# A change to a kernel

A Trainium2 kernel in Tile. Each change is traced through the code before it is run; then its result is given, and at the end why.

## The inputs

From the reference program:

~~~python
D_MODEL = 1024
BATCH = 1
SEQ = 256
DEPTH = 2
N_A_LAYERS = (DEPTH + 1) // 2
N_C_LAYERS = DEPTH // 2
D_FF = 4 * D_MODEL
EPS = 1e-6
NEG = -1e30
CONV_WIDTH = D_MODEL // 2
CONV_GROUPS = 8
CONV_K = 3
MLA_HEADS = 8
MLA_NOPE = 64
MLA_ROPE = 32
MLA_V = 64
MLA_KV_RANK = 256
MLA_Q_RANK = 3 * MLA_KV_RANK
ROPE_THETA = 10000.0
MLA_Q_BLOCK = 128
A_IN = 3 * CONV_WIDTH + MLA_Q_RANK + MLA_KV_RANK + MLA_ROPE
A_MIX = CONV_WIDTH + MLA_HEADS * MLA_V
NSA_HEADS = 16
NSA_GROUPS = 4
NSA_REP = NSA_HEADS // NSA_GROUPS
NSA_DH = 64
CMP_LEN = 32
CMP_STRIDE = 16
SLC_LEN = 64
N_SEL = 16
WINDOW = 512
NSA_Q_BLOCK = 32
FORCE_BONUS = 1e4
KV_W = NSA_GROUPS * NSA_DH
C_MIX = NSA_HEADS * NSA_DH
C_IN = C_MIX + 6 * KV_W + 3 * NSA_HEADS
kernel_name = "hybrid_shortconv_mla_nsa_trunk"
_drawn_inputs = setup_inputs
def setup_inputs(seed: int = 0) -> dict:
    key = jax.random.key(seed)
    ks = jax.random.split(key, 24)
    nA, nC, D = N_A_LAYERS, N_C_LAYERS, D_MODEL
    gain = lambda k, shape: 1.0 + _normal(k, shape, 0.05)
    return {
        "x": _normal(ks[0], (BATCH, SEQ, D), 1.0),
        "norm_mix_pre": gain(ks[1], (DEPTH, D)),
        "norm_mix_post": gain(ks[2], (DEPTH, D)),
        "norm_mlp_pre": gain(ks[3], (DEPTH, D)),
        "norm_mlp_post": gain(ks[4], (DEPTH, D)),
        "mlp_w1": _normal(ks[5], (DEPTH, D, D_FF), D ** -0.5),
        "mlp_w2": _normal(ks[6], (DEPTH, D_FF, D), D_FF ** -0.5),
        "a_w_in": _normal(ks[7], (nA, D, A_IN), D ** -0.5),
        "a_conv_w": _normal(ks[8], (nA, CONV_K, CONV_WIDTH), CONV_K ** -0.5),
        "a_q_norm": gain(ks[9], (nA, MLA_Q_RANK)),
        "a_w_q_up": _normal(ks[10], (nA, MLA_Q_RANK, MLA_HEADS * (MLA_NOPE + MLA_ROPE)), MLA_Q_RANK ** -0.5),
        "a_kv_norm": gain(ks[11], (nA, MLA_KV_RANK)),
        "a_w_kv_up": _normal(ks[12], (nA, MLA_KV_RANK, MLA_HEADS * (MLA_NOPE + MLA_V)), MLA_KV_RANK ** -0.5),
        "a_w_out": _normal(ks[13], (nA, A_MIX, D), A_MIX ** -0.5),
        "c_w_in": _normal(ks[14], (nC, D, C_IN), D ** -0.5),
        "c_cmp_pe_k": _normal(ks[15], (nC, CMP_LEN, NSA_DH), 0.1),
        "c_cmp_w1_k": _normal(ks[16], (nC, CMP_LEN, NSA_DH, NSA_DH), (CMP_LEN * NSA_DH) ** -0.5),
        "c_cmp_w2_k": _normal(ks[17], (nC, NSA_DH, NSA_DH), NSA_DH ** -0.5),
        "c_cmp_pe_v": _normal(ks[18], (nC, CMP_LEN, NSA_DH), 0.1),
        "c_cmp_w1_v": _normal(ks[19], (nC, CMP_LEN, NSA_DH, NSA_DH), (CMP_LEN * NSA_DH) ** -0.5),
        "c_cmp_w2_v": _normal(ks[20], (nC, NSA_DH, NSA_DH), NSA_DH ** -0.5),
        "c_w_out": _normal(ks[21], (nC, C_MIX, D), C_MIX ** -0.5),
    }
def setup_inputs(seed=0):
    import zlib
    import numpy as np
    out = dict(_drawn_inputs(seed))
    spreads = {}
    factors = {'a_q_norm': 7.798, 'a_kv_norm': 4.996, 'c_cmp_pe_k': 8.0}
    for name, (base, spread) in spreads.items():
        noise = np.random.default_rng([zlib.crc32(name.encode()), seed]).standard_normal(out[name].shape)
        drawn = base * np.exp(spread * noise) if base else spread * noise
        out[name] = __import__('jax').numpy.asarray(drawn.astype(out[name].dtype))
    for name, factor in factors.items():
        out[name] = (out[name] * factor).astype(out[name].dtype)
    return out
~~~

## The kernel

This version passes the check below. Parts that the changes do not touch are left out, as marked.

~~~python
import heapq
from contextlib import ExitStack
import numpy as np
import concourse.bass as bass
import concourse.tile as tile
from concourse import mybir
from concourse._compat import with_exitstack
F32 = mybir.dt.float32
F32R = mybir.dt.float32r
AF = mybir.ActivationFunctionType
OP = mybir.AluOpType
AX = mybir.AxisListType
PSUM = bass.MemoryType.PSUM
P = 128
S = 256
D = 1024
EPS = 1e-6
NEG = -1e30
BIG = 3e38
A_HEADS = 8
C_HEADS = 16
GRP = 4
# ... lines 23 to 27 left out
class Trunk:
    def __init__(self, ctx, tc, A, out):
        self.tc, self.nc, self.A, self.out = tc, tc.nc, A, out
        self.cp = ctx.enter_context(tc.tile_pool(name="consts", bufs=1))
        self.mp = ctx.enter_context(tc.tile_pool(name="main", bufs=1))
        self.wp = ctx.enter_context(tc.tile_pool(name="weights", bufs=1))
        self.pa = ctx.enter_context(tc.tile_pool(name="acc", bufs=2, space=PSUM))
        self.pt = ctx.enter_context(tc.tile_pool(name="trp", bufs=2, space=PSUM))
        self.pool_no = 0
        self.clk, self.pend, self.seq, self.busy = 0.0, [], 0, False
# ... lines 38 to 48 left out
    def defer(self, ns, fn):
        heapq.heappush(self.pend, (self.clk + ns, self.seq, fn))
        self.seq += 1
    def rxof(self, rx, t):
        self.need(lambda: rx[t] is not None)
        return rx[t]
# ... lines 55 to 60 left out
    def mm(self, ps, a, b, start, stop, passes=1):
        self.nc.tensor.matmul(ps, a, b, start=start, stop=stop)
        n = 1
        for d in b.shape[1:]:
            n *= d
        self.tick(passes * max(25.0, n / 2.4 + 2.5))
    def tr(self, dst, src):
        self.nc.tensor.transpose(dst, src, self.ident)
        self.tick(109.0)
    def tr_r(self, dst, src):
        self.nc.tensor.transpose(dst.bitcast(F32R), src, self.ident_r)
        self.tick(56.0)
    def mm3(self, ps, x, w, start, stop):
        (xh, xl), (wh, wl) = x, w
        self.mm(ps, xh, wh, start, False)
        self.mm(ps, xh, wl, False, False)
        self.mm(ps, xl, wh, False, stop)
# ... lines 78 to 80 left out
    def small(self, w, tag, bufs=4):
        return self.mp.tile([P, w], F32, name=tag, tag=tag, bufs=bufs)
    def scratch(self, tag):
        return self.mp.tile([P, 512], F32, name=tag, tag=tag, bufs={"sq": 1, "pst": 2}[tag])
    def trp(self):
        return self.pt.tile([P, 4, P], F32, name="tr", tag="tr", bufs=2)
    def rstd_of(self, ms, eps, name):
        nc = self.nc
        r = self.mp.tile([P, 1], F32, name=name, tag="rstd", bufs=8)
        e = self.small(1, "mse")
        if isinstance(ms, tuple):
            nc.vector.tensor_scalar(e, ms[0], ms[1], eps, OP.add, OP.add)
        else:
            nc.vector.tensor_scalar(e, ms, eps, None, OP.add)
        nc.gpsimd.tensor_tensor(r, e, self.mhalf, op=OP.pow)
        return r
    def open_extra(self):
        self.xs = ExitStack()
        self.xp = self.xs.enter_context(self.pool("extra", side="right"))
    def close_extra(self):
        self.xs.close()
    def chunk(self, ap, k, n, pool_hi=False, extra=False):
        nc = self.nc
        raw = self.wp.tile([P, 1024], F32, name="raw", tag="raw", bufs=4)[:, :k * n]
        nc.sync.dma_start(raw, ap)
        pool, tag, bufs = (self.xp, "x", XB) if extra else (self.wp, "w", WB)
        hi = pool.tile([P, 1024], F32R, name=tag + "hi", tag=tag + "hi", bufs=bufs)[:, :k * n]
        lo = pool.tile([P, 1024], F32R, name=tag + "lo", tag=tag + "lo", bufs=bufs)[:, :k * n]
        m = k * n // 2
        for i in range(2):
            sl = slice(i * m, (i + 1) * m)
            if pool_hi:
                nc.gpsimd.tensor_scalar(hi[:, sl], raw[:, sl], 1.0, 1.0, OP.mult, OP.mult)
            else:
                nc.scalar.activation(hi[:, sl], raw[:, sl], AF.Copy)
            nc.vector.tensor_tensor(lo[:, sl], raw[:, sl], hi[:, sl].bitcast(F32), op=OP.subtract)
        return hi.rearrange("p (k n) -> p k n", k=k), lo.rearrange("p (k n) -> p k n", k=k)
    def acc(self, i):
        return self.pa.tile([P, 512], F32, name=f"acc{i % 2}", tag=f"acc{i % 2}", bufs=2)
    def xslice(self, x, t, kt):
        self.need(lambda: x[t][kt // 4] is not None)
        h, l = x[t][kt // 4]
        return h[:, kt % 4, :], l[:, kt % 4, :]
    def kstep(self, ps, x, t, kt, w, i, first, last):
        self.mm3(ps, self.xslice(x, t, kt), (w[0][:, i, :], w[1][:, i, :]), first, last)
    def chunks(self, wname, j, cs, k, n, pool_hi=False, extra=0):
        return [self.chunk(self.A[wname][j, c], k, n, pool_hi, i < extra) for i, c in enumerate(cs)]
    def group(self, x, wname, j, nkt, n, epi, side, k=2, order=(0, 1), cs=None, major="t"):
        for _ in self.group_steps(x, wname, j, nkt, n, epi, side, k, order, cs, major):
            pass
    def group_steps(self, x, wname, j, nkt, n, epi, side, k=2, order=(0, 1), cs=None, major="t"):
        if cs is None:
            cs = self.chunks(wname, j, range(nkt // k), k, n)
        ps = {}
        if major == "t":
            seq = [(t, kt) for t in order for kt in range(nkt)]
        else:
            seq = [(t, c * k + i) for c in range(nkt // k) for t in order for i in range(k)]
        for t, kt in seq:
            if t not in ps:
                ps[t] = self.acc(side)[:, :n]
            self.kstep(ps[t], x, t, kt, cs[kt // k], kt % k, kt == 0, kt == nkt - 1)
            if kt == nkt - 1:
                epi(t, ps[t])
            yield
    def xt_tile(self, part):
        return self.mp.tile([P, 4, P], F32R, name="xt" + part, tag="xt" + part, bufs=4)
    def split_scaled(self, parts):
        with self.tc.high_priority():
            self.split_scaled_(parts)
    def split_scaled_(self, parts):
        nc = self.nc
        for hi, lo, src, gcol in parts:
# ... lines 154 to 168 stand in the diff
        for i in range(2):
            self.nc.scalar.activation(self.scratch("sq"), self.X[t][:, i * 512:(i + 1) * 512], AF.Square,
                                      scale=1.0 / 32.0, accum_out=ms[:, i:i + 1])
        return self.rstd_of((ms[:, 0:1], ms[:, 1:2]), EPS, "rx")
    def square_sum(self, ms, i, src):
        with self.tc.high_priority():
            self.nc.scalar.activation(self.scratch("sq"), src, AF.Square, scale=1.0 / 32.0, accum_out=ms[:, i:i + 1])
    def finish(self, *a):
        with self.tc.high_priority():
            self.finish_(*a)
    def finish_(self, t, accs, ms, gp, idx, x, rx):
        nc = self.nc
        r = self.rstd_of((ms[:, 0:1], ms[:, 1:2]), EPS, "rp")
        for i in range(2):
            sl = slice(i * 512, (i + 1) * 512)
            tmp = self.scratch("pst")
            nc.vector.scalar_tensor_tensor(tmp, accs[i], r, gp[:, sl], OP.mult, OP.mult)
            nc.vector.tensor_tensor(self.X[t][:, sl], self.X[t][:, sl], tmp, op=OP.add)
            if idx == 4:
# ... lines 188 to 194 stand in the diff
            self.defer(5500.0, norm)
    def gain_post(self, i):
        g = self.mp.tile([P, D], F32, name="gpost", tag="gpost", bufs=1)
        self.nc.sync.dma_start(g, self.A["gpost"][i:i + 1, :].to_broadcast([P, D]))
        return g
    def two_sided(self, x, wname, nkt, fin, k=2, tail=4, head=None, ahead=None):
        W = self.A[wname]
        ps = [[None, None], [None, None]]
        begun = set()
        if head is not None:
# ... lines 205 to 208 left out
        def steps(c, cg, t, w):
            if ps[cg][t] is None:
                ps[cg][t] = self.acc(cg)
            for i in range(k):
                kt = c * k + i
                self.kstep(ps[cg][t], x, t, kt, w, i, (cg, t) not in begun, kt == nkt - 1)
                begun.add((cg, t))
        body = (nkt - tail) // k
        for c in range(body):
            for cg in range(2):
                if cg == 0 and c < done:
                    continue
                w = self.chunk(W[cg, c], k, 512)
                for t in range(2):
                    steps(c, cg, t, w)
        cs = [(c, cg, self.chunk(W[cg, c], k, 512)) for cg in range(2) for c in range(body, nkt // k)]
        if ahead is not None:
            ahead()
        for t in range(2):
            ms = self.small(2, "ms")
            for c, cg, w in cs:
# ... lines 230 to 233 left out
    def w1_ahead(self, layer):
        self.open_extra()
        self.ahead = self.chunks(f"w1_{layer}", 0, range(4), 2, 512, extra=XB)
    def mlp(self, layer, x, rx, fin):
        nc, A = self.nc, self.A
        with self.pool("hid") as hp:
            gp = self.gain_post(2 * layer + 1)
            hid = [[None] * 8 for _ in range(2)]
            def epi_for(j):
                def epi(t, ps):
                    r = hp.tile([P, 512], F32, name="hr", tag="hr", bufs=2)
                    nc.scalar.activation(r, ps, AF.Relu, scale=self.rxof(rx, t))
                    s = hp.tile([P, 512], F32, name="hs", tag="hs", bufs=3)
                    nc.vector.tensor_tensor(s, r, r, op=OP.mult)
                    def later():
                        pt = self.trp()
                        for i in range(4):
                            self.tr(pt[:, i, :], s[:, i * P:(i + 1) * P])
                        h = hp.tile([P, 4, P], F32R, name=f"hh{t}_{j}")
                        l = hp.tile([P, 4, P], F32R, name=f"hl{t}_{j}")
                        nc.scalar.activation(h, pt, AF.Copy)
                        nc.vector.tensor_tensor(l, pt, h.bitcast(F32), op=OP.subtract)
                        hid[t][j] = (h, l)
                    self.defer(3500.0, later)
                return epi
            self.group(x, f"w1_{layer}", 0, 8, 512, epi_for(0), 0, cs=self.ahead)
            self.close_extra()
            for j in range(1, 8):
                self.group(x, f"w1_{layer}", j, 8, 512, epi_for(j), j)
            def ahead():
                self.open_extra()
                self.ahead = self.chunks("c_in", 0, range(4), 2, 512, extra=XB)
            self.two_sided(hid, f"w2_{layer}", 32, lambda t, accs, ms: fin(t, accs, ms, gp),
                           ahead=ahead if layer == 0 else None)
    def mixer_a(self, x, rx, fin):
        nc, A = self.nc, self.A
        with ExitStack() as st:
            lp = st.enter_context(self.pool("la"))
            pp = st.enter_context(self.pool("laps", space=PSUM))
            qs = [lp.tile([P, A_HEADS, 96], F32, name=f"qs{t}") for t in range(2)]
            ks = [lp.tile([P, A_HEADS, 96], F32, name=f"ks{t}") for t in range(2)]
            vs = [lp.tile([P, A_HEADS, 64], F32, name=f"vs{t}") for t in range(2)]
            krr = [lp.tile([P, 32], F32, name=f"krr{t}") for t in range(2)]
            kin = [lp.tile([P, 32], F32, name=f"kin{t}") for t in range(2)]
            gcs = [lp.tile([P, 512], F32, name=f"gcs{t}") for t in range(2)]
            gbs = [lp.tile([P, 512], F32, name=f"gbs{t}") for t in range(2)]
            rope_t = lp.tile([P, 2, 2, 16], F32, name="rope")
            mask = lp.tile([P, 256], F32, name="mask")
            uT = lp.tile([P, 4, 2 + S], F32, name="uT")
            cT = [[None, None], [None, None]]
# ... lines 284 to 323 stand in the diff
                def heads_t(src, dst, j, t, name):
                    def fn():
                        pt = self.trp()
                        for i in range(4):
                            self.tr(pt[:96, i, :], src[t][:, 4 * j + i, :])
                        d = dst[:, 4 * j:4 * j + 4, t * P:(t + 1) * P]
                        if t == 0:
                            nc.scalar.activation(d, pt[:96], AF.Copy)
                        else:
                            nc.vector.tensor_copy(d, pt[:96])
                        ready[name, j, t] = True
                    return fn
                def epi_q(j):
                    def epi(t, ps):
                        q4 = qs[t][:, 4 * j:4 * j + 4, :]
                        p4 = ps.rearrange("p (h d) -> p h d", h=4)
                        qr = lp.tile([P, 128], F32, name="qr", tag="qr", bufs=2).rearrange("p (h d) -> p h d", h=4)
                        nc.scalar.activation(qr, p4[:, :, 64:96], AF.Copy, scale=rq[t])
                        nc.scalar.activation(q4[:, :, 0:64], p4[:, :, 0:64], AF.Copy, scale=rq[t])
                        self.rope(q4[:, :, 64:96], qr, rope_t[:, t], 4)
                        self.defer(3500.0, heads_t(qs, qT, j, t, "q"))
                    return epi
# ... lines 346 to 367 stand in the diff
            mla = [[ap.tile([P, 4, P], F32R, name=f"ml{c}{t}") for c in "hl"] for t in range(2)]
# ... lines 369 to 385 stand in the diff
                self.defer(3400.0, lambda: head_t(h, pr))
            def head_t(h, pr):
                ptp = self.trp()
                self.tr(ptp[:, 0, :], pr[0])
                self.tr(ptp[:, 1, :], pr[1][:, 0:128])
                self.tr(ptp[:, 2, :], pr[1][:, 128:256])
                psb = ap.tile([P, 384], F32, name="psb", tag="psb", bufs=2)
                nc.vector.tensor_copy(psb.rearrange("p (a b) -> p a b", a=3), ptp[:, 0:3, :])
                self.defer(1200.0, lambda: head_pv(h, psb))
            def head_pv(h, psb):
                if h % 2 == 0:
                    yps[0] = pp.tile([P, 512], F32, name="yp", tag="yp", bufs=1)[:, :256]
                y = yps[0]
                o = y[64 * (h % 2):64 * (h % 2) + 64, :]
                self.mm(o, vs[0][:, h, :], psb[:, 0:256], True, False, 4)
                self.mm(o[:, 128:256], vs[1][:, h, :], psb[:, 256:384], False, True, 4)
                if h % 2 == 1:
                    for t in range(2):
                        mh, ml = mla[t]
                        nc.scalar.activation(mh[:, h // 2, :], y[:, t * P:(t + 1) * P], AF.Copy)
                        nc.vector.tensor_tensor(ml[:, h // 2, :], y[:, t * P:(t + 1) * P],
                                                mh[:, h // 2, :].bitcast(F32), op=OP.subtract)
                if h == A_HEADS - 1:
# ... lines 409 to 416 stand in the diff
                def later():
                    pt = self.trp()
                    for i in range(4):
                        self.tr(pt[:, i, :], u[:, i * P:(i + 1) * P])
                    nc.scalar.activation(uT[:, :, 2 + t * P:2 + (t + 1) * P], pt, AF.Copy)
                self.defer(1500.0, later)
            self.group(x, "a_in", 2, 8, 512, epi_hv, 0)
            def epi_gb(t, ps):
                nc.scalar.activation(gbs[t], ps, AF.Copy, scale=self.rxof(rx, t))
                cv = ap.tile([P, 4, P], F32, name="cv", tag="cv", bufs=2)
                for i in range(4):
                    w = self.cols[:, 40 + 3 * i:43 + 3 * i]
# ... lines 429 to 431 left out
                    nc.vector.scalar_tensor_tensor(a, u[1], w[:, 1:2], a, OP.mult, OP.add)
                    nc.vector.scalar_tensor_tensor(a, u[2], w[:, 2:3], a, OP.mult, OP.add)
                def later():
# ... lines 435 to 437 left out
                    for i in range(4):
                        self.tr(pt[:, i, :], gbs[t][:, i * P:(i + 1) * P])
                    nc.vector.tensor_tensor(cv, pt, cv, op=OP.mult)
                    nc.scalar.activation(mh, cv, AF.Copy)
                    nc.vector.tensor_tensor(ml, cv, mh.bitcast(F32), op=OP.subtract)
                    mixT[t][1] = (mh, ml)
                self.defer(1500.0, later)
            self.group(x, "a_in", 3, 8, 512, epi_gb, 1)
            gp = self.gain_post(0)
            self.two_sided(mixT, "a_out", 8, lambda t, accs, ms: fin(t, accs, ms, gp), ahead=lambda: self.w1_ahead(0))
    def rope(self, dst, src, tab, h):
# ... lines 449 to 452 left out
        x1, x2 = src[:, :, 0:16], src[:, :, 16:32]
# ... lines 454 to 458 left out
        nc.vector.tensor_tensor(dst[:, :, 16:32], dst[:, :, 16:32], a[:, :, 16:32], op=OP.add)
    def compress_blocks(self, pool, pp, z, tok, t):
        nc = self.nc
        pt = self.trp()
        for g in range(GRP):
            self.tr(pt[:, g, :], tok[:, g, :])
        nc.scalar.activation(z[0:64, 0:4, t * P:(t + 1) * P], pt[0:64], AF.Copy)
        lo = max(t * P - 1, 0)
        nc.vector.tensor_copy(z[64:128, 0:4, lo:(t + 1) * P - 1], pt[64:128, :, 1 - t:])
    def compress(self, pool, pp, z, w1, name, hout):
        nc = self.nc
        ph = pp.tile([P, 512], F32, name="sc", tag="sc", bufs=2)
        for i in range(16):
            self.mm(ph[0:64, 0:75], w1[:, i, :], z[:, :, 2 * i:2 * i + 225:16], i == 0, i == 15, 4)
# ... lines 473 to 475 left out
        nc.vector.tensor_scalar(xx, ph[0:64, 0:60], b, None, OP.add)
        y = pool.tile([64, 60], F32, name=name + "y")
        nc.vector.tensor_tensor(y, xx, xx, op=OP.mult)
        nc.vector.tensor_scalar(y, y, 0.044715, 1.0, OP.mult, OP.add)
        nc.vector.tensor_tensor(y, y, xx, op=OP.mult)
        nc.scalar.activation(y, y, AF.Exp, scale=-2.0 * 0.7978845608028654)
        nc.vector.tensor_scalar(y, y, 1.0, None, OP.add)
        nc.vector.reciprocal(y, y)
        hout(xx.rearrange("p (g n) -> p g n", g=GRP), y.rearrange("p (g n) -> p g n", g=GRP))
    def mixer_c(self, x, rx, fin):
        nc, A = self.nc, self.A
        with ExitStack() as st:
            lp = st.enter_context(self.pool("ca"))
            pp = st.enter_context(self.pool("caps", space=PSUM))
            cbias = lp.tile([P, 2, C_HEADS, 16], F32, name="cbias")
            has = lp.tile([P, 2], F32, name="has")
# ... lines 492 to 501 left out
            qT = [[lp.tile([P, 4, P], F32R, name=f"qT{t}{j}") for j in range(4)] for t in range(2)]
# ... lines 503 to 505 left out
            def rq_of(t):
                if rq[t] is None:
                    rq[t] = self.mp.tile([P, 1], F32, name=f"rq8{t}")
                    nc.vector.tensor_scalar(rq[t], self.rxof(rx, t), 0.125, None, OP.mult)
                return rq[t]
            with self.pool("cmp") as kp:
# ... lines 512 to 517 left out
                hv = kp.tile([64, GRP, 3, 16], F32, name="hv")
                nc.gpsimd.memset(hv, 0.0)
                left = [0]
                def epi_c(t, ps):
                    src = ps.rearrange("p (b d) -> p b d", b=8)[:, :, None, :].to_broadcast([P, 8, 2, 64])
                    nc.scalar.activation(tok[t].rearrange("p b (c d) -> p b c d", c=2), src, AF.Copy, scale=self.rxof(rx, t))
                    for i in range(2):
                        def fn(i=i):
                            self.compress_blocks(kp, pp, z[i], tok[t][:, 4 * i:4 * i + 4, :], t)
                            if t == 1:
                                self.defer(1500.0, lambda: fold(i))
                        self.defer(2200.0 + 700.0 * i, fn)
# ... lines 530 to 542 left out
                    ph = pp.tile([P, 512], F32, name="sc", tag="sc", bufs=2)
# ... lines 544 to 549 left out
                def last_v():
                    ph = pp.tile([P, 512], F32, name="sc", tag="sc", bufs=2)
# ... lines 552 to 554 left out
                    for par in range(2):
                        dst = vcs.rearrange("p (a b) d -> p a b d", b=2)[:, :, par, 64 * par:64 * par + 64]
                        src = ph[0:48, 0:256].rearrange("p (a b d) -> p a b d", a=2, b=2)[:, :, par, :]
# ... lines 558 to 560 left out
                def epi_k(t, ps):
# ... lines 562 to 577 left out
                    for i, (src, dst) in enumerate(((h, kTh), (l, kTl))):
                        for br in range(2):
                            self.defer(2200.0 + 1200.0 * i + 600.0 * br,
                                       lambda src=src, dst=dst, br=br: later(src, dst, br))
                def epi_v(br):
# ... lines 583 to 601 left out
                cs = self.ahead
# ... lines 603 to 617 left out
            def epi_q(j):
                def epi(t, ps):
                    q8 = qp.tile([P, 8, P], F32R, name="q8", tag="q8", bufs=1)
                    p8 = ps.rearrange("p (h d) -> p h d", h=8)
                    r = rq_of(t)
                    nc.scalar.activation(q8[:, :, 0:64], p8, AF.Copy, scale=r)
                    nc.vector.scalar_tensor_tensor(q8[:, :, 64:128], p8, r, q8[:, :, 0:64].bitcast(F32),
                                                   OP.mult, OP.subtract)
                    def later(i):
                        pt = self.trp()
                        for r in range(4):
                            self.tr_r(pt[:, r, :], q8[:, 4 * i + r, :])
                        nc.scalar.activation(qT[t][2 * j + i], pt, AF.Copy)
                        got.add((2 * j + i, t))
                    for i in range(2):
                        self.defer(1800.0 + 600.0 * i, lambda i=i: later(i))
                return epi
# ... lines 635 to 638 left out
            def out_steps():
                cs = self.chunks("c_out", 0, range(2), 2, 512, True)
# ... lines 641 to 661 left out
            def head_qk(gp, g, t, r):
                self.need(lambda: (g, t) in got)
                if (g, "b") not in biases:
                    b = biases[g, "b"] = qp.tile([P, REP, 256], F32, name="bias", tag="bias", bufs=2)
                    nc.sync.dma_start(b, A["bias"][:, g])
                bias = biases[g, "b"]
                h, nk = 4 * g + r, (t + 1) * P
                nb = t + 1
                sp = pp.tile([P, 512], F32, name="sc", tag="sc", bufs=2)[:, :2 * nk]
                for i, k in enumerate((kTh, kTl)):
                    self.mm(sp, qT[t][g][:, r, :], k[:, g, :, 0:nb, :].rearrange("p a b c -> p a (b c)"),
                            i == 0, i == 1)
                pb = qp.tile([P, 2 * nk], F32, name=f"pbn{t}", tag=f"pbn{t}", bufs=4)
                nm, sm, cf = self.small(2, "nm2"), self.small(2, "sm2"), self.small(2, "cf2")
                for br in range(2):
                    sl = slice(br * nk, (br + 1) * nk)
                    nc.vector.tensor_tensor_reduce(pb[:, sl], sp[:, sl], bias[:, r, 256 - nk:], -1.0, BIG,
                                                   OP.add, OP.min, nm[:, br:br + 1])
                    nc.scalar.activation(pb[:, sl], pb[:, sl], AF.Exp, bias=nm[:, br:br + 1], scale=-1.0,
                                         accum_out=sm[:, br:br + 1])
                nc.vector.reciprocal(sm, sm)
                nc.vector.tensor_tensor(cf, gates[t][:, 1:3, h], sm, op=OP.mult)
                for br in range(2):
                    sl = slice(br * nk, (br + 1) * nk)
                    nc.gpsimd.tensor_scalar(pb[:, sl], pb[:, sl], cf[:, br:br + 1], 1.0, OP.mult, OP.mult)
                return pb
            def head_t(gp, g, t, r, pb):
# ... lines 689 to 694 left out
                for b in range(n):
                    self.tr(pt[:, b, :], pb[:, b * P:(b + 1) * P])
                nc.scalar.activation(ph[:, :, r, :], pt[:, 0:n, :], AF.Copy)
                nc.vector.tensor_tensor(pl[:, :, r, :], pt[:, 0:n, :], ph[:, :, r, :].bitcast(F32), op=OP.subtract)
            def unit_pv(gp, g, t):
# ... lines 700 to 702 left out
                for b in range(2 * nb):
                    br, kb = b // nb, b % nb
                    vs = slice(par * P, (par + 1) * P)
# ... lines 706 to 708 left out
                mms.append((vcs[:, g, :], ("ptc", g, t)))
                for i, (a, b) in enumerate(mms):
                    pvq.append((gp, g, t, a, b, par == 0 and i == 0, par == 1 and i == len(mms) - 1))
            def pv(n):
                for _ in range(min(n, len(pvq))):
# ... lines 714 to 718 left out
                    self.mm(yps[gp, t], a, b, first, last)
                    if last:
# ... lines 721 to 723 left out
                        nc.scalar.activation(m2, y, AF.Copy)
# ... lines 725 to 730 left out
            for i, hd in enumerate(seq):
                if hd is not None:
                    gp, g, t, r = hd
                    if g % 2 == 0 and t == 1 and r == 0:
                        if gp == 1:
                            while fills[0] is not None:
                                fill(0, 650.0)
                            credit[0] = 0.0
                        for tt in (1, 0):
                            self.need(lambda: (2 * gp, tt) in got and (2 * gp + 1, tt) in got)
                            fns += self.cmp_scores(qp, pp, qT[tt], kc, cbias[:, tt], gates[tt], gp, tt, ptc)
                    prob[i] = head_qk(*hd)
                pv(4 if hd is not None else 8)
# ... lines 744 to 752 left out
                if 0 <= j < len(heads):
                    head_t(*heads[j], prob.pop(j))
                    if heads[j][3] == REP - 1:
                        late.append(heads[j][:3])
# ... lines 757 to 759 left out
            while fills[1] is not None:
# ... lines 761 to 764 left out
    def cmp_scores(self, qp, pp, qT, kc, cbias, gates, gp, t, ptc):
        nc = self.nc
        sp = pp.tile([P, 512], F32, name="sc", tag="sc", bufs=2)
        for h in range(8):
            g, r = 2 * gp + h // 4, h % 4
            self.mm(sp[:, h * 32:(h + 1) * 32], qT[g][:, r, :], kc[:, g].rearrange("p c n -> p (c n)"), True, True, 4)
        s3 = qp.tile([P, 8, 16], F32, name="cs3", tag="cs3", bufs=2)
        nc.vector.tensor_reduce(s3, sp[:, 0:256].rearrange("p (h c n) -> p h n c", h=8, c=2), AX.X, OP.add)
        nc.vector.tensor_tensor(s3, s3, cbias[:, 8 * gp:8 * gp + 8, :], op=OP.add)
        m = self.small(8, "cmx")
        nc.vector.tensor_reduce(m, s3, AX.X, OP.max)
        nc.vector.tensor_tensor(s3, s3, m[:, :, None].to_broadcast([P, 8, 16]), op=OP.subtract)
        nc.scalar.activation(s3, s3, AF.Exp)
        z = self.small(8, "csm")
        nc.vector.tensor_reduce(z, s3, AX.X, OP.add)
# ... lines 780 to 783 left out
        nc.scalar.activation(pc[:, :, 0:3:2, :], s3[:, :, None, :].to_broadcast([P, 8, 2, 16]), AF.Copy)
        nc.vector.tensor_tensor(pc[:, :, 1, :], s3, pc[:, :, 0, :].bitcast(F32), op=OP.subtract)
        def later(i):
# ... lines 787 to 790 left out
            nc.scalar.activation(o.rearrange("p (a b) -> p a b", a=4), pt[0:48], AF.Copy)
            ptc[2 * gp + i, t] = o
        return [lambda i=i: later(i) for i in range(2)]
    def start(self, x):
        nc, A = self.nc, self.A
        W = A["a_in"]
        cs = []
        with self.pool("init") as ip:
            raws = [ip.tile([P, 8, P], F32, name=f"x0{t}") for t in range(2)]
            def part(t, q):
                nc.sync.dma_start(raws[t][:, 4 * q:4 * q + 4, :], A["xT"][t, :, 4 * q:4 * q + 4, :])
                h, l = self.xt_tile("h"), self.xt_tile("l")
                self.split_scaled_([(h[:, i, :], l[:, i, :], raws[t][:, 4 * q + i, :],
# ... lines 804 to 815 stand in the diff
            self.rx0[t] = self.xnorm(t)
        nc.sync.dma_start(self.ident, A["ident"])
        nc.scalar.activation(self.ident_r, self.ident, AF.Copy)
        return cs
    def run(self):
        nc, A = self.nc, self.A
        self.ident = self.cp.tile([P, P], F32, name="ident")
        self.ident_r = self.cp.tile([P, P], F32R, name="ident_r")
# ... lines 824 to 829 stand in the diff
        self.rx0 = rx
        with self.tc.manual_schedule(engines={mybir.EngineType.PE}):
            for layer in range(2):
                for part in range(2):
                    idx = 2 * layer + part + 1
                    nx, nrx = [[None, None], [None, None]], [None, None]
                    def fin(t, accs, ms, gp, idx=idx, nx=nx, nrx=nrx):
                        self.finish(t, accs, ms, gp, idx, nx, nrx)
                    if part == 1:
                        self.mlp(layer, x, rx, fin)
                    elif layer == 0:
                        self.mixer_a(x, rx, fin)
                    else:
                        self.mixer_c(x, rx, fin)
                    x, rx = nx, nrx
@with_exitstack
def trunk(ctx: ExitStack, tc: tile.TileContext, A, out):
    Trunk(ctx, tc, A, out).run()
def _rows(w, k, n):
    K, N = w.shape
    r = w.reshape(K // (P * k), k, P, N // n, n).transpose(3, 0, 2, 1, 4)
    return np.ascontiguousarray(r.reshape(N // n, K // (P * k), P, k * n))
def _columns(v):
    return v.reshape(-1, P).T
def _pack(i):
    f = np.float32
# ... lines 856 to 860 left out
    a["cols"] = np.concatenate(
        [_columns(i["norm_mix_pre"][0]), _columns(i["norm_mlp_pre"][0]), _columns(i["norm_mix_pre"][1]),
         _columns(i["norm_mlp_pre"][1]), _columns(i["a_q_norm"][0]), _columns(i["a_kv_norm"][0]), cw], axis=1)
    a["gpost"] = np.stack([i["norm_mix_post"][0], i["norm_mlp_post"][0], i["norm_mix_post"][1],
                           i["norm_mlp_post"][1]])
    a["ident"] = np.eye(P, dtype=f)
    for l in range(2):
        a[f"w1_{l}"] = _rows(i["mlp_w1"][l], 2, 512)
        a[f"w2_{l}"] = _rows(i["mlp_w2"][l], 2, 512)
# ... lines 870 to 876 stand in the diff
    kv = i["a_w_kv_up"][0].reshape(256, 8, 2, 64).transpose(0, 2, 1, 3).reshape(256, 1024)
    a["a_kv"] = _rows(kv, 2, 512)
    wo = i["a_w_out"][0]
    a["a_out"] = _rows(np.concatenate([wo[512:], wo[:512]], axis=0), 2, 512)
    w = i["c_w_in"][0]
    q, kvs, gts = w[:, 0:1024], w[:, 1024:2560].reshape(D, 6, 256), w[:, 2560:2608]
    order = [kvs[:, j] for j in (0, 1, 2, 4)]
    a["c_in"] = _rows(np.concatenate(order + [q], axis=1), 2, 512)
    a["c_v0"] = _rows(np.concatenate([kvs[:, 3], gts], axis=1), 2, 304)
    a["c_v1"] = _rows(kvs[:, 5], 4, 256)
    wo = i["c_w_out"][0].reshape(2, 2, 4, 64, D).transpose(0, 2, 1, 3, 4).reshape(D, D)
    a["c_out"] = _rows(wo, 2, 512)
    for n in "kv":
        a["cw1_" + n] = i["c_cmp_w1_" + n][0].reshape(16, 2, 64, 64).transpose(1, 2, 0, 3).reshape(P, 16, 64)
        pe = np.zeros((P, 256), f)
        pe[:, 0:32:2] = i["c_cmp_pe_" + n][0].reshape(16, 2, 64).transpose(1, 2, 0).reshape(P, 16)
        a["pe_" + n] = pe
    a["w2k"] = np.concatenate([i["c_cmp_w2_k"][0]] * 2, axis=1)
    a["w2v"] = i["c_cmp_w2_v"][0]
    pos = np.arange(S, dtype=f)
    inv = (f(10000.0) ** (-np.arange(16, dtype=f) / f(16))).astype(f)
    ang = pos[:, None] * inv[None, :]
    rope = np.stack([np.cos(ang), np.sin(ang)], axis=1).astype(f)
    a["rope"] = rope.reshape(2, P, 2, 16).transpose(1, 0, 2, 3)
    qi, ki = np.arange(P)[:, None], np.arange(256)[None, :] - P
    live = ki <= qi
    a["mask"] = np.where(live, 0.0, NEG).astype(f)
    slopes = (2.0 ** (-8.0 * np.arange(1, C_HEADS + 1) / C_HEADS)).astype(f)
    dist = (qi - ki).astype(f)
    bias = np.where(live[:, None, :], -(slopes[None, :, None] * dist[:, None, :]), f(NEG)).astype(f)
    a["bias"] = bias.reshape(P, GRP, REP, 256)
    n = np.arange(16)
    centre = (n * 16 + 15.5).astype(f)
    t = np.arange(S)
# ... lines 911 to 913 left out
    cb = np.where(ok[:, None, :], cb, f(NEG)).astype(f)
# ... lines 915 to 917 left out
    return {k: np.ascontiguousarray(v) for k, v in a.items()}
def kernel(**inputs):
    import concourse.bacc as bacc
    from concourse.bass_utils import run_bass_kernel_spmd
    packed = _pack({k: np.asarray(v) for k, v in inputs.items()})
    nc = bacc.Bacc("TRN2", target_bir_lowering=False, num_devices=1)
    A, arrays = {}, {}
    for k, v in packed.items():
        arrays["in_" + k] = v
        A[k] = nc.dram_tensor("in_" + k, v.shape, mybir.dt.from_np(v.dtype), kind="ExternalInput").ap()
    out = nc.dram_tensor("out_0", (S, D), F32, kind="ExternalOutput").ap()
    with tile.TileContext(nc) as tc:
        trunk(tc, A, out)
    r = run_bass_kernel_spmd(nc, [arrays], core_ids=[0])
    return r.results[0]["out_0"].reshape(1, S, D)
~~~

## The check

Each version is built for the chip and then run in the instruction-level simulator with its race detector on. The run must end, and the outputs must be finite and agree with the reference within bounds. A version can fail by a data race, a semaphore race, a deadlock, NaN or inf, wrong values, a read of memory that it has not written, or a refusal by the build. The simulator fills memory that was never written with NaN and refuses most reads of bytes that still belong to an earlier tile. Tile gives a tile its slot at its first write; tiles of one tag take their slots in the order in which the code first writes them, while other ready work may be reordered; a deadlock over slots is found when the kernel is built. The race detector takes semaphore waits and drains, with what follows from them, as order. Queue order serves between TensorE's matmuls and transposes, except in the row-tile case below; on another engine it does not order a compute instruction's write after an earlier compute instruction's read, whatever the distance. It also counts as data races, when nothing orders them, two engines on one PSUM bank and 32-partition quadrant, reads included; two matmuls from different row tiles of one tiling mode into one bank and quadrant; and two Pool instructions in which different Q7 cores both read or both write the same 16 partitions, the cores being counted from each operand's start partition. A wait on an engine's compute instruction covers its earlier compute instructions. Most reads of SBUF or PSUM bytes last written under another tensor's name are refused, padding included.

## Change 1, to the kernel above

~~~diff
--- before.py
+++ after.py
@@ -154,15 +154,13 @@
             nc.scalar.activation(hi, src, AF.Copy, scale=gcol)
         for hi, lo, src, gcol in parts:
             nc.vector.scalar_tensor_tensor(lo, src, gcol, hi.bitcast(F32), OP.mult, OP.subtract)
-    def transposed(self, src, q, gcols, res, new=None):
+    def transposed(self, src, gcols, res, q, new=None, n=4):
         new = new or self.xt_tile
         h, l = new("h"), new("l")
         ps = self.trp()
-        for i in range(4):
-            kt = 4 * q + i
-            self.tr(ps[:, i, :], src[:, kt * P:(kt + 1) * P])
-        self.split_scaled([(h[:, i, :], l[:, i, :], ps[:, i, :], gcols[:, 4 * q + i:4 * q + i + 1])
-                           for i in range(4)])
+        for i in range(n):
+            self.tr(ps[:, i, :], src[:, i * P:(i + 1) * P])
+        self.split_scaled([(h[:, i, :], l[:, i, :], ps[:, i, :], gcols[:, i:i + 1]) for i in range(n)])
         res[q] = (h, l)
     def xnorm(self, t):
         ms = self.small(2, "ms")
@@ -188,7 +186,7 @@
                 nc.sync.dma_start(self.out[t * P:(t + 1) * P, sl], self.X[t][:, sl])
             else:
                 self.defer(3600.0 + 1300.0 * i, lambda i=i: self.transposed(
-                    self.X[t], i, self.cols[:, 8 * idx:8 * idx + 8], x[t]))
+                    self.X[t][:, 512 * i:512 * i + 512], self.cols[:, 8 * idx + 4 * i:8 * idx + 4 * i + 4], x[t], i))
         if idx < 4:
             def norm():
                 rx[t] = self.xnorm(t)
@@ -284,40 +282,41 @@
             rq, rkv = [None, None], [None, None]
             nc.gpsimd.memset(uT[:, :, 0:2], 0.0)
             with self.pool("lc") as cpool:
-                cqs = [cpool.tile([P, 1024], F32, name=f"cqs{t}") for t in range(2)]
+                cqs = [cpool.tile([P, 768], F32, name=f"cqs{t}") for t in range(2)]
+                ckvs = [cpool.tile([P, 256], F32, name=f"ckvs{t}") for t in range(2)]
                 cms = [cpool.tile([P, 4], F32, name=f"cms{t}") for t in range(2)]
+                ckvT = [[None], [None]]
                 seen = [0]
-                def ctile(part):
-                    seen[0] += 1
-                    return cpool.tile([P, 4, P], F32R, name=f"ct{part}{seen[0]}")
+                def ctile(n):
+                    def new(part):
+                        seen[0] += 1
+                        return cpool.tile([P, n, P], F32R, name=f"ct{part}{seen[0]}")
+                    return new
+                def epi_gc(t, ps):
+                    nc.scalar.activation(gcs[t], ps, AF.Copy, scale=self.rxof(rx, t))
+                def epi_kv(t, ps):
+                    nc.scalar.activation(ckvs[t], ps, AF.Copy, scale=self.rxof(rx, t))
+                    nc.scalar.activation(self.scratch("sq")[:, :256], ckvs[t], AF.Square, scale=1.0 / 16.0,
+                                         accum_out=cms[t][:, 2:3])
+                    self.defer(1300.0, lambda: self.transposed(ckvs[t], self.cols[:, 38:40], ckvT[t], 0, ctile(2), 2))
+                    rkv[t] = self.rstd_of(cms[t][:, 2:3], EPS, "rkv")
                 def epi_a(t, ps):
                     nc.scalar.activation(cqs[t][:, 0:512], ps, AF.Copy, scale=self.rxof(rx, t))
                     nc.scalar.activation(self.scratch("sq"), cqs[t][:, 0:512], AF.Square,
                                          scale=(96.0 / 768.0) ** 0.5, accum_out=cms[t][:, 0:1])
-                    self.defer(1500.0, lambda: self.transposed(cqs[t], 0, self.cols[:, 32:40], cT[t], ctile))
+                    self.defer(1500.0, lambda: self.transposed(cqs[t], self.cols[:, 32:36], cT[t], 0, ctile(4)))
                 def epi_b(t, ps):
                     nc.scalar.activation(cqs[t][:, 512:768], ps[:, 0:256], AF.Copy, scale=self.rxof(rx, t))
                     nc.scalar.activation(kin[t], ps[:, 256:288], AF.Copy, scale=self.rxof(rx, t))
+                    self.defer(1500.0, lambda: self.transposed(cqs[t][:, 512:], self.cols[:, 36:38], cT[t], 1,
+                                                               ctile(2), 2))
                     nc.scalar.activation(self.scratch("sq")[:, :256], cqs[t][:, 512:768], AF.Square,
                                          scale=(96.0 / 768.0) ** 0.5, accum_out=cms[t][:, 1:2])
                     rq[t] = self.rstd_of((cms[t][:, 0:1], cms[t][:, 1:2]), 96.0 * EPS, "rq")
                     self.rope(krr[t][:, None, :], kin[t][:, None, :], rope_t[:, t], 1)
                     nc.gpsimd.tensor_copy(ks[t][:, :, 64:96], krr[t][:, None, :].to_broadcast([P, A_HEADS, 32]))
-                def epi_c(t, ps):
-                    nc.scalar.activation(cqs[t][:, 768:1024], ps, AF.Copy, scale=self.rxof(rx, t))
-                    nc.scalar.activation(self.scratch("sq")[:, :256], cqs[t][:, 768:1024], AF.Square,
-                                         scale=1.0 / 16.0, accum_out=cms[t][:, 2:3])
-                    self.defer(1500.0, lambda: self.transposed(cqs[t], 1, self.cols[:, 32:40], cT[t], ctile))
-                    rkv[t] = self.rstd_of(cms[t][:, 2:3], EPS, "rkv")
-                def epi_gc(t, ps):
-                    nc.scalar.activation(gcs[t], ps, AF.Copy, scale=self.rxof(rx, t))
-                cs = self.start(x)
-                nc.sync.dma_start(rope_t, A["rope"])
-                nc.sync.dma_start(mask, A["mask"])
-                self.group(x, "a_in", 0, 8, 512, epi_a, 0, cs=cs, major="c")
-                self.group(x, "a_b", 0, 8, 288, epi_b, 1)
-                self.group(x, "a_c", 0, 8, 256, epi_c, 0, k=4)
-                ap = None
+                    for j in range(2):
+                        self.defer(3000.0 + 1500.0 * j, heads_t(ks, kT, j, t, "k"))
                 qT = lp.tile([96, A_HEADS, S], F32, name="qT")
                 kT = lp.tile([96, A_HEADS, S], F32, name="kT")
                 ready = {}
@@ -346,22 +345,22 @@
                 def epi_k(t, ps):
                     nc.scalar.activation(ks[t][:, :, 0:64], ps.rearrange("p (h d) -> p h d", h=8), AF.Copy,
                                          scale=rkv[t])
-                    for j in range(2):
-                        self.defer(2500.0 + 1000.0 * j, heads_t(ks, kT, j, t, "k"))
                 def epi_v(t, ps):
                     nc.vector.tensor_scalar(vs[t], ps.rearrange("p (h d) -> p h d", h=8), rkv[t], None, OP.mult)
-                class Late:
-                    def __init__(self, of, part):
-                        self.of, self.part = of, part
-                    def __getitem__(self, i):
-                        p = self.of[1]
-                        return None if p is None else (p[0][:, self.part], p[1][:, self.part])
-                ckv = [Late(cT[t], slice(2, 4)) for t in range(2)]
-                kvs = [self.chunks("a_kv", j, [0], 2, 512) for j in range(1)]
-                self.group(ckv, "a_kv", 0, 2, 512, epi_k, 1, cs=kvs[0])
-                self.group(cT, "a_qup", 0, 6, 384, epi_q(0), 0)
-                self.group(cT, "a_qup", 1, 6, 384, epi_q(1), 1)
-                self.group(ckv, "a_kv", 1, 2, 512, epi_v, 0)
+                self.open_extra()
+                cs = self.start(x)
+                c2 = self.chunks("a_c", 0, range(2), 4, 256, extra=2)
+                nc.sync.dma_start(rope_t, A["rope"])
+                nc.sync.dma_start(mask, A["mask"])
+                self.group(x, "a_in", 0, 8, 512, epi_gc, 1, cs=cs, major="c")
+                self.group(x, "a_c", 0, 8, 256, epi_kv, 0, k=4, cs=c2)
+                self.close_extra()
+                self.group(x, "a_in", 1, 8, 512, epi_a, 1)
+                self.group(ckvT, "a_kv", 0, 2, 512, epi_k, 0)
+                self.group(x, "a_b", 0, 8, 288, epi_b, 1)
+                self.group(ckvT, "a_kv", 1, 2, 512, epi_v, 0)
+                self.group(cT, "a_qup", 0, 6, 384, epi_q(0), 1)
+                self.group(cT, "a_qup", 1, 6, 384, epi_q(1), 0)
             ap = st.enter_context(self.pool("lat"))
             self.ap = ap
             mixT = [[None, None], [None, None]]
@@ -369,17 +368,17 @@
             yps = [None]
             def head_qk(h):
                 pr = []
+                sc = pp.tile([P, 512], F32, name="sc", tag="sc", bufs=1)
+                sps = [sc[:, 0:128], sc[:, 128:384]]
                 for t in range(2):
                     self.need(lambda: ("q", h // 4, t) in ready and ("k", h // 4, t) in ready)
+                    self.mm(sps[t], qT[:, h, t * P:(t + 1) * P], kT[:, h, :(t + 1) * P], True, True, 4)
+                for t in range(2):
                     nk = (t + 1) * P
-                    sp = pp.tile([P, 512], F32, name="sc", tag="sc", bufs=1)[:, :nk]
-                    self.mm(sp, qT[:, h, t * P:(t + 1) * P], kT[:, h, :nk], True, True, 4)
-                    nm = self.small(1, "nm")
-                    pb = ap.tile([P, 256], F32, name="pb", tag="pb", bufs=4)[:, :nk]
-                    nc.vector.tensor_tensor_reduce(pb, sp, mask[:, 256 - nk:], -1.0, BIG, OP.add, OP.min, nm)
-                    sm = self.small(1, "sm")
+                    nm, sm, rs = self.small(1, "nm"), self.small(1, "sm"), self.small(1, "rs")
+                    pb = ap.tile([P, nk], F32, name=f"pb{t}", tag=f"pb{t}", bufs=2)
+                    nc.vector.tensor_tensor_reduce(pb, sps[t], mask[:, 256 - nk:], -1.0, BIG, OP.add, OP.min, nm)
                     nc.scalar.activation(pb, pb, AF.Exp, bias=nm, scale=-1.0, accum_out=sm)
-                    rs = self.small(1, "rs")
                     nc.vector.reciprocal(rs, sm)
                     nc.gpsimd.tensor_scalar(pb, pb, rs, 1.0, OP.mult, OP.mult)
                     pr.append(pb)
@@ -409,8 +408,7 @@
                     for t in range(2):
                         mixT[t][0] = mla[t]
             for h in range(A_HEADS):
-                self.defer(2500.0 + 3000.0 * h, lambda h=h: head_qk(h))
-            self.group(x, "a_in", 1, 8, 512, epi_gc, 1)
+                self.defer(500.0 + 3000.0 * h, lambda h=h: head_qk(h))
             def epi_hv(t, ps):
                 u = ap.tile([P, 512], F32, name="cu", tag="cu", bufs=2)
                 nc.vector.scalar_tensor_tensor(u, ps, self.rxof(rx, t), gcs[t], OP.mult, OP.mult)
@@ -804,12 +802,12 @@
                                     self.cols[:, 4 * q + i:4 * q + i + 1]) for i in range(4)])
                 x[t][q] = (h, l)
             part(0, 0)
-            cs.append(self.chunk(W[0, 0], 2, 512))
+            cs.append(self.chunk(W[0, 0], 2, 512, pool_hi=True))
             part(1, 0)
-            cs.append(self.chunk(W[0, 1], 2, 512))
+            cs.append(self.chunk(W[0, 1], 2, 512, pool_hi=True))
             part(0, 1)
             part(1, 1)
-            cs.append(self.chunk(W[0, 2], 2, 512))
+            cs.append(self.chunk(W[0, 2], 2, 512, extra=True))
             cs.append(self.chunk(W[0, 3], 2, 512))
         for t in range(2):
             nc.sync.dma_start(self.X[t], A["x"][t * P:(t + 1) * P, :])
@@ -824,6 +822,7 @@
         self.cols = self.cp.tile([P, 52], F32, name="cols")
         self.mhalf = self.cp.tile([P, 1], F32, name="mhalf")
         nc.vector.memset(self.mhalf, -0.5)
+        nc.scalar.activation(self.small(1, "warm"), self.mhalf, AF.Exp)
         nc.sync.dma_start(self.cols, A["cols"])
         self.X = [self.mp.tile([P, D], F32, name=f"X{t}") for t in range(2)]
         x, rx = [[None, None], [None, None]], [None, None]
@@ -870,7 +869,7 @@
     w = i["a_w_in"][0]
     gb, gc, hv = w[:, 0:512], w[:, 512:1024], w[:, 1024:1536]
     cq, ckv, kr = w[:, 1536:2304], w[:, 2304:2560], w[:, 2560:2592]
-    a["a_in"] = _rows(np.concatenate([cq[:, :512], gc, hv, gb], axis=1), 2, 512)
+    a["a_in"] = _rows(np.concatenate([gc, cq[:, :512], hv, gb], axis=1), 2, 512)
     a["a_b"] = _rows(np.concatenate([cq[:, 512:], kr], axis=1), 2, 288)
     a["a_c"] = _rows(ckv, 4, 256)
     a["a_qup"] = _rows(i["a_w_q_up"][0], 2, 384)
~~~

### Trace

1. The hunks in order.
 - `transposed` takes a pre-sliced `src`, pre-sliced `gcols`, and a count `n`. It touches tag `tr` and the result lists.
 - `finish_` passes `self.X[t][:, 512*i:...]` and a four-column gain slice.
 - `mixer_a` lc part: `cqs` shrinks to 768 columns. `ckvs`, `ckvT` and sized `ctile` are new, `epi_c` becomes `epi_kv`, and the k transposes are deferred from `epi_b`.
 - Group order becomes gc, kv, cq, a_kv 0, a_b, a_kv 1, qup 0, qup 1, with an `extra` pool around the first two.
 - `head_qk` uses one `sc` bank for both t. Tags `pb0`/`pb1` have two slots each.
 - The heads start at 500, and the gc group is removed there.
 - `start` uses `pool_hi` for two chunks and `extra` for one.
 - `run` adds a warm-up Exp. `_pack` swaps cq and gc in `a_in`.

2. Indices of `transposed`. For `finish_` with i=1, the old form read X columns 512..1023 with gains 8·idx+4..+7. The new form slices the same columns and the same gains. For cq, q=0 uses columns 0..511 with `cols[32:36]`. q=1 uses 512..767 with `cols[36:38]`, n=2. For ckv, `cols[38:40]` is a_kv_norm: 4·8=32 norm columns, then 6 for q, then 2. All match `_pack`.

3. Result lists. `xslice` takes `x[t][kt//4]` and index `kt%4`. The qup group has nkt=6, so kt=4,5 hit entry 1 at indices 0,1, which a 2-wide `ctile` covers. The kv group has nkt=2, so kt=0,1 hit `ckvT[t][0]`. Only `ps[:, 0:2]` is read when n=2, so no unwritten PSUM bytes are touched. `cms` columns 0 and 1 are written by `epi_a` and `epi_b`, and column 2 by `epi_kv`. Column 3 is never read.

4. Is `ks` whole when transposed? Columns 0:64 are written by `epi_k` in group a_kv 0, which finishes in code before group a_b. Columns 64:96 come from `nc.gpsimd.tensor_copy(ks[t][:, :, 64:96], ...)` in `epi_b`, just before `self.defer(3000.0 + 1500.0 * j, heads_t(ks, kT, j, t, "k"))`. Both writers precede the reader in program order, so Tile records both dependencies. `heads_t`, `kT` and `ready` are closure names, bound before any group runs.

5. Are the scales set in time? `epi_kv` assigns `rkv[t]` in group a_c, before `epi_k` and `epi_v`. `epi_b` assigns `rq[t]` after `cms` column 0 was written by `epi_a`, whose group is earlier. `rope_t` is loaded before the groups. `gcs` is filled by the first group and read by `epi_hv`. With `a_in` now [gc, cq, hv, gb], group 0 feeds `epi_gc`, 1 feeds `epi_a`, and 2 and 3 stay. The values are consistent.

6. Do deferred closures outlive the lc pool? The transposes of `cqs` and `ckvs` fill lists that the qup and a_kv groups demand through `need`, for both t. They have therefore run before the `with` ends. The q and k head transposes read `qs` and `ks` in `la`, which remains open.

7. Weights. `chunk(W[0, 2], ..., extra=True)` needs `self.xp`, opened by `self.open_extra()` before `self.start(x)`. Then `c2` takes two more, three `x` tiles in all. `XB` is in a left-out line. If it were 2, the third would wait for matmuls of chunk 2 of the first group, and on the PE those precede every a_c matmul. There is no cycle. `c2` chunks hold 4·256=1024 columns, matching `k=4`. `close_extra` follows the last a_c matmul in code, and `w1_ahead` opens a new one.

8. `pool_hi=True` makes Pool write F32R `hi` from SBUF `raw`, with no PSUM involved. All operands start at partition 0 and span 128, so each core stays on its own 16 partitions. The following DVE subtract gets a Tile wait.

9. `head_qk` bank use. `sc[:, 0:128]` and `sc[:, 128:384]` cover 1536 bytes of one 2 KiB bank. The second `start=True` clears written-bits over the bank and leaves the data, as the Trainium skill's PSUM page states. The first product is complete with one matmul, so nothing more accumulates there. DVE reads against a PE write in this bank are serialised by Tile's bank tracking. Both matmuls use row start 0.

10. Could another `head_qk` run between the two matmuls and block on the single `sc` slot? That would put its matmul ahead of the one needed to release the slot, a deadlock. `need` pops only if q or k is missing. `epi_k`'s halves are ready from a_b's defers (3000 and 4500), ahead of a_kv 1 and both qup groups. q j=0 is due 3500 after its group, and qup 1 lasts about 36·162=5.9 µs. q j=1 is due 3500 after the end, while head 4 is due at 12500. So `need` pops nothing. `tick` stands in left-out lines. A `busy` field is initialised beside it, and how it guards nesting is not printed.

11. `pb` slots. Old: four slots, two per head. New: two per t, again two heads. Head 0 runs at 500 and its `head_t` falls due near 4.5 µs, before head 2 at 6500. For middle and last heads the spacing repeats. Under `need` the heap order keeps `head_t(h)` before `head_qk(h+2)`. `head_t` reads `pr[0]` 128 wide and `pr[1]` 256 wide, matching the `nk` shapes.

12. Accumulators. Sides run 1,0,1,0,1,0,1,0, then hv 0, gb 1. With two slots per tag, each wait is for an epilogue already written. The warm-up Exp reads `mhalf` after its memset and writes a tile nobody reads. Both are legal.

13. Space. lc holds 6144+2048+16384 bytes, about 24.6 KB, and init 8192 more, beside `extra`. In the passing code `lat` beside `extra` held about 31.7 KB, so the total there could grow by about 1 KB over a known one. WB, XB and omitted tiles prevent a total.

14. Weighing. Order, indices, names and packing close. The riskiest new access is the shared `sc` bank in `head_qk`, closed by single-matmul products and by readiness before the heads start. Residual doubt is the SBUF peak with `extra` open and the unseen `tick`. The forecast is a pass.

Verdict before the run: it passes the check (chance of passing: 84 in 100).

### Result

The version passed the check.

## Why change 1 passed

A near version produced NaN or inf:

~~~text
NonfiniteError: tr_559 has 16384 nan elements, 33.33333333333333%
~~~

From that version to this one:

~~~diff
--- before.py
+++ after.py
@@ -316,4 +316,6 @@
                     self.rope(krr[t][:, None, :], kin[t][:, None, :], rope_t[:, t], 1)
                     nc.gpsimd.tensor_copy(ks[t][:, :, 64:96], krr[t][:, None, :].to_broadcast([P, A_HEADS, 32]))
+                    for j in range(2):
+                        self.defer(3000.0 + 1500.0 * j, heads_t(ks, kT, j, t, "k"))
                 qT = lp.tile([96, A_HEADS, S], F32, name="qT")
                 kT = lp.tile([96, A_HEADS, S], F32, name="kT")
@@ -344,6 +346,4 @@
                     nc.scalar.activation(ks[t][:, :, 0:64], ps.rearrange("p (h d) -> p h d", h=8), AF.Copy,
                                          scale=rkv[t])
-                    for j in range(2):
-                        self.defer(2500.0 + 1000.0 * j, heads_t(ks, kT, j, t, "k"))
                 def epi_v(t, ps):
                     nc.vector.tensor_scalar(vs[t], ps.rearrange("p (h d) -> p h d", h=8), rkv[t], None, OP.mult)
@@ -369,15 +369,15 @@
             def head_qk(h):
                 pr = []
+                sc = pp.tile([P, 512], F32, name="sc", tag="sc", bufs=1)
+                sps = [sc[:, 0:128], sc[:, 128:384]]
                 for t in range(2):
                     self.need(lambda: ("q", h // 4, t) in ready and ("k", h // 4, t) in ready)
+                    self.mm(sps[t], qT[:, h, t * P:(t + 1) * P], kT[:, h, :(t + 1) * P], True, True, 4)
+                for t in range(2):
                     nk = (t + 1) * P
-                    sp = pp.tile([P, 512], F32, name="sc", tag="sc", bufs=1)[:, :nk]
-                    self.mm(sp, qT[:, h, t * P:(t + 1) * P], kT[:, h, :nk], True, True, 4)
-                    nm = self.small(1, "nm")
-                    pb = ap.tile([P, 256], F32, name="pb", tag="pb", bufs=4)[:, :nk]
-                    nc.vector.tensor_tensor_reduce(pb, sp, mask[:, 256 - nk:], -1.0, BIG, OP.add, OP.min, nm)
-                    sm = self.small(1, "sm")
+                    nm, sm, rs = self.small(1, "nm"), self.small(1, "sm"), self.small(1, "rs")
+                    pb = ap.tile([P, nk], F32, name=f"pb{t}", tag=f"pb{t}", bufs=2)
+                    nc.vector.tensor_tensor_reduce(pb, sps[t], mask[:, 256 - nk:], -1.0, BIG, OP.add, OP.min, nm)
                     nc.scalar.activation(pb, pb, AF.Exp, bias=nm, scale=-1.0, accum_out=sm)
-                    rs = self.small(1, "rs")
                     nc.vector.reciprocal(rs, sm)
                     nc.gpsimd.tensor_scalar(pb, pb, rs, 1.0, OP.mult, OP.mult)
~~~

The delicate place is `ks[t]`, which has two writers. `epi_k` fills columns 0:64, and the Pool `tensor_copy(ks[t][:, :, 64:96], ...)` in `epi_b` fills the rotary part. The new order runs `self.group(ckvT, "a_kv", 0, ...)` before `a_b`, so `epi_b` is now the later writer. The defer of `heads_t(ks, kT, j, t, "k")` stands in `epi_b`, directly after that copy. Every key transpose is therefore traced after both writes, and Tile makes it wait for them.

The near version kept the defer in `epi_k`, 2500 and 3500 ns ahead. The `a_b` matmuls need 8·3·122.5 = 2940 ns before the first `epi_b`, so a transpose can fall due first. It is then traced before the write, and no dependency can hold it back. The message fits exactly: `pt[:96]` over four heads has 96·4·128 = 49152 elements, and partitions 64 to 95 hold 32·4·128 = 16384 of them, which is 33.33%. The read `ptp[:, 0:3, :]` in `head_t` would give the same counts for one block of three, but the near version's head lines are those of the kernel before the change, which passed.

In the kernel before the change, `epi_b` ran before `epi_k`, so group order protected the same lines. The rule comes from the code and Tile's description: dependencies follow traced order, so a read traced before its writer gets none. The simulator's NaN fill exposes it. On a chip, stale bytes would enter the keys (not run).

The trace in hindsight. The forecast was right. Step 4 decided it: it named both writers of `ks` and placed both ahead of the deferred reader. One detail of step 10 is false: "ahead of a_kv 1 and both qup groups". For t=1 the defers fall due 3000 and 4500 ns after `a_b`, so neither is ahead of `a_kv` 1. The matmuls of `a_kv` 1 take 12·215.8 = 2590 ns, and deferred transposes that run among them can add several hundred more, so the first falls due near the end of that group and the second in the first `a_qup` group. Its conclusion stands, because the matmuls of that `a_qup` group take 36·162.5 = 5850 ns and the heads start after the second. Steps 7 and 13 rested on the unprinted `XB`, and step 10 on the unprinted `tick`. The pass settles the build's space and slot doubts and, for this run, the nesting doubt.

To carry over. When groups are reordered and a tile is filled by several epilogues, check that each deferred reader is traced after every epilogue that writes the bytes it reads, as here by queuing it from the one that now writes last, since a delay in nanoseconds creates no dependency.
